# A change to a kernel

A Trainium2 kernel in raw Bass. Each change is traced through the code before it is run; then its result is given, and at the end why.

## The inputs

From the reference program:

~~~python
D_MODEL = 1024
BATCH = 1
SEQ = 256
DEPTH = 1
GRID_W = 64
CTX_LEN = 256
D_MIX = D_MODEL
RET_DIM = 64
RET_WIDTH = D_MIX // 2
RET_HEADS = RET_WIDTH // RET_DIM
RWKV_DIM = 64
RWKV_WIDTH = D_MIX - RET_WIDTH
RWKV_HEADS = RWKV_WIDTH // RWKV_DIM
DECAY_LORA = 64
ICLR_LORA = 64
GATE_LORA = 128
CHUNK = 128
CONV_W = 3
N_EXPERTS = 16
EC_CAPACITY = 2
D_EXPERT = D_MODEL
ROPE_BASE = 10000.0
NORM_EPS = 1e-6
RWKV_GN_EPS = 64e-5
RET_COLS = 5 * RET_WIDTH
RWKV_SPLITS = (RWKV_WIDTH, RWKV_WIDTH, RWKV_WIDTH, DECAY_LORA, DECAY_LORA, ICLR_LORA, GATE_LORA, GATE_LORA)
RWKV_COLS = sum(RWKV_SPLITS)
D_IN = RET_COLS + RWKV_COLS
DEPTH_2 = 2
HEAD_DIM = 64
N_MIXERS = 4
GROUP_WIDTH = D_MODEL // N_MIXERS
N_HEADS = GROUP_WIDTH // HEAD_DIM
ROPE_THETA = 10000.0
EPS = 1e-6
Q_BLOCK = 128
NEG_INF = -1e30
NSA_CMP_LEN = 32
NSA_CMP_STRIDE = 16
NSA_SLC_LEN = 64
NSA_TOP_N = 16
NSA_WINDOW = 512
NSA_FORCED_LOCAL = 2
DIFF_HALF = HEAD_DIM // 2
MLSTM_CHUNK = 64
MLSTM_CONV = 4
def setup_inputs(seed=0):
    out = dict(first_inputs(seed))
    for name, value in second_inputs(seed + 1).items():
        if name != "x":
            out[name + "_2"] = value
    return out
def setup_inputs(seed=0):
    import zlib
    import numpy as np
    out = dict(_drawn_inputs(seed))
    spreads = {}
    factors = {'rwkv_lnx_b': 5.495,
     'diff_norm_2': 5.199,
     'mlstm_conv_b_2': 4.265,
     'mlstm_norm_2': 7.881,
     'norm_ffn_2': 3.16,
     'nsa_cmp_pos_2': 3.262}
    for name, (base, spread) in spreads.items():
        noise = np.random.default_rng([zlib.crc32(name.encode()), seed]).standard_normal(out[name].shape)
        drawn = base * np.exp(spread * noise) if base else spread * noise
        out[name] = jnp.asarray(drawn.astype(out[name].dtype))
    for name, factor in factors.items():
        out[name] = (out[name] * factor).astype(out[name].dtype)
    return out
~~~

## The kernel

This version passes the check below. Parts that the changes do not touch are left out, as marked.

~~~python
from contextlib import ExitStack
import numpy as np
import concourse.bass as bass
from concourse import mybir
ALU = mybir.AluOpType
ACT = mybir.ActivationFunctionType
AX = mybir.AxisListType.X
F32 = mybir.dt.float32
P = 128
D = 1024
T = 256
KT = D // P
TT = T // P
NB = 5
NX = 4
SLOT = 4096
# ... lines 17 to 23 left out
NE = 16
CAP = 2 * T // NE
STREAM = (
# ... lines 27 to 30 left out
    + [("w_moe", i) for i in range(6 * NE)]
# ... lines 32 to 35 left out
for _l in range(2):
    STREAM += [("w_in_2", 7 * _l + i) for i in range(7)] + [("w_out_2", 2 * _l + i) for i in range(2)]
    for _i in range(FCH):
        STREAM += [("w_gate_2", FCH * _l + _i), ("w_up_2", FCH * _l + _i)]
    STREAM += [("w_down_2", FCH * _l + _i) for _i in range(FCH)]
class Arena:
    def __init__(self, nc, words):
        self.t = nc.alloc_sbuf_tensor("arena", [P, words], F32)
        self.low, self.high = 0, words
    def view(self, at, shape):
        n = int(np.prod(shape))
        v = self.t[:, at:at + n]
        names = "abcd"[:len(shape)]
        if len(shape) > 1:
            v = v.rearrange(f"p ({' '.join(names)}) -> p {' '.join(names)}",
                            **{names[i]: shape[i] for i in range(len(shape))})
        return v
    def keep(self, *shape):
        at = self.low
        self.low += int(np.prod(shape))
        assert self.low <= self.high, (self.low, self.high)
        return self.view(at, shape)
    def temp(self, *shape):
        self.high -= int(np.prod(shape))
        assert self.low <= self.high, (self.low, self.high)
        return self.view(self.high, shape)
class WeightStream:
    def __init__(self, nc, arrays):
        self.arrays = arrays
        self.ring = nc.alloc_sbuf_tensor("weight_ring", [P, NB, SLOT], F32)
        self.landed = [nc.alloc_semaphore(f"weights_landed_{i}") for i in range(NB + NX)]
        self.used = nc.alloc_semaphore("weight_slot_used")
        self.loaded = 0
# ... lines 69 to 75 stand in the diff
        for n in range(len(STREAM)):
            if n < first:
                place.append(n % NB)
            elif n < end:
                at = (n - first) % turns
                place.append((first + at) % NB if at < NB else at)
            else:
                place.append((first + n - end) % NB)
        self.place = place
        self.before = [max((m for m in range(n) if place[m] == place[n]), default=-1) for n in range(len(STREAM))]
        self.count = [place[:n + 1].count(place[n]) for n in range(len(STREAM))]
    def slot(self, n):
        at = self.place[n]
# ... lines 89 to 99 stand in the diff
    def await_landed(self, engine, n):
        engine.wait_ge(self.landed[self.place[n]], 16 * self.count[n])
    def take(self, pe):
        n = self.read
        pe.wait_ge(self.landed[self.place[n]], 16 * self.count[n])
        self.read += 1
        return self.slot(n).rearrange("p (k n) -> p k n", n=512)
def chain(engine, sem):
    count = [0]
    def link(instruction):
        instruction.then_inc(sem, 1)
        count[0] += 1
        engine.wait_ge(sem, count[0])
    return link
def keep_busy(nc, K, bank, count):
    for _ in range(count):
        nc.tensor.matmul(K.ps[:, bank, :], K.ident, K.ident.unsqueeze(1).broadcast_to([P, 4, P]),
                         start=True, stop=True, skip_group_check=True)
def partial_modulation(nc, K, bank, cond, w, bias, used):
    for k in range(4):
        if k == 0:
            nc.tensor.matmul(bank[0:32], K.ones[0:1, 0:32], bias, start=True, stop=False, tile_position=(0, 0),
# ... lines 122 to 139 left out
def modulate_and_norm(nc, K):
    A, W = K.A, K.W
    top = A.high
    x_ctx, x_lat = A.temp(TT, D), A.temp(TT, D)
    h = A.temp(2 * TT, D)
# ... lines 145 to 148 left out
    brow = A.temp(2 * D)
    gmod, shift = A.temp(KT, 2), A.temp(KT, 2)
    sumsq, rstd, ms, root = (A.temp(4) for _ in range(4))
    columns = [i for name, i in STREAM[:4]]
# ... lines 153 to 156 left out
    with nc.cleanup_on_exit():
        in_small, in_x, ones_set = K.sem("conditioning_landed"), K.sem("x_landed"), K.sem("ones_set")
        silu_done, cond_ready, sel_ready = K.sem("silu_done"), K.sem("cond_ready"), K.sem("sel_ready")
# ... lines 160 to 164 left out
        with nc.Block() as block:
            @block.sync
            def _(sp):
                sp.dma_start(cT, K.dram["cT"]).then_inc(in_small, 16)
                sp.dma_start(brow[0:1, :], K.dram["b_mod"][:, 0:2 * D]).then_inc(in_small, 16)
# ... lines 170 to 174 left out
                W.load_to(sp, NB)
                W.load_ahead(sp, 4)
            @block.gpsimd
            def _(pool):
                nc.gpsimd.memset(K.ones, 1.0).then_inc(ones_set, 1)
# ... lines 180 to 185 left out
            def _(pe):
# ... lines 187 to 195 left out
                def combine(c):
# ... lines 197 to 199 left out
                    for b in range(4):
                        last = nc.tensor.matmul(K.ps[:, 2 + c % 2, 2 * b:2 * b + 2], part[:, c % 2, P * b:P * b + P], K.sel,
# ... lines 202 to 215 left out
                pe.wait_ge(sel_ready, 1)
# ... lines 217 to 224 left out
                keep_busy(nc, K, 0, 2)
# ... lines 226 to 228 left out
            def _(act):
# ... lines 230 to 241 left out
                for j in range(4):
                    nc.scalar.activation(h[:, j, :], tile(j), ACT.Square, accum_out=sumsq[:, j:j + 1]).then_inc(squares, 1)
# ... lines 244 to 260 left out
            def _(dve):
# ... lines 262 to 278 left out
                for s in range(2):
                    nc.vector.tensor_copy(cond[:, :, 16 * s:16 * s + 16],
                                          cT[:, KT * s:KT * s + KT].unsqueeze(2).broadcast_to([P, KT, 16])).then_inc(cond_ready, 1)
                nc.vector.tensor_reduce(K.sel, K.ident.rearrange("p (k i c) -> p i c k", i=2, c=16)[:, :, 0, :], AX,
                                        ALU.add).then_inc(sel_ready, 1)
                dve.wait_ge(squares, 4)
                nc.vector.tensor_scalar(ms, sumsq, 1.0 / D, EPS, ALU.mult, ALU.add).then_inc(ms_ready, 1)
# ... lines 286 to 305 left out
    A.high = top
def project_and_retain(nc, K):
    A, W = K.A, K.W
    low, high = A.low, A.high
# ... lines 310 to 333 left out
    with nc.cleanup_on_exit():
# ... lines 335 to 341 left out
        rooted, inverted, spread_made, folded = K.sem("rooted"), K.sem("inverted"), K.sem("spread_made"), K.sem("folded")
        y_read = K.sem("y_read")
        with nc.Block() as block:
# ... lines 345 to 357 left out
            def _(pe):
                slot = [-1, None]
# ... lines 360 to 398 left out
                def scores(b):
# ... lines 400 to 402 left out
                    for i in range(2):
                        rows = slice(HD * i, HD * i + HD)
# ... lines 405 to 479 left out
            def _(act):
# ... lines 481 to 486 left out
                for b in range(4):
                    act.wait_ge(y_made, b + 1)
                    if b >= 2:
                        act.wait_ge(folded, b - 1)
# ... lines 491 to 497 left out
            def _(dve):
# ... lines 499 to 521 left out
                def keep_state(d):
                    link(nc.vector.tensor_tensor(q_dec[:, d], qT, q_decay[:, d], ALU.mult))
                    dve.wait_ge(state_made, d + 1)
                    nc.vector.tensor_tensor(state[:, d], K.ps[:, 4 + d, :].rearrange("p (b v) -> p b v", v=P),
                                            K.head_ones.unsqueeze(1).broadcast_to([P, 4, P]), ALU.mult).then_inc(state_kept, 1)
# ... lines 527 to 547 left out
                def finish(b):
# ... lines 549 to 553 left out
                    nc.vector.tensor_tensor(K.mixT[:, b, :], n[:, 0:T], n[:, T:2 * T], ALU.add).then_inc(folded, 1)
# ... lines 555 to 596 left out
    A.low, A.high = low, high
def project_and_prepare(nc, K):
    A, W = K.A, K.W
    NS = T // C
    K.rwkv_low = A.low
    K.w0, K.w2, K.a2 = A.keep(H), A.keep(512), A.keep(512)
    K.g2 = A.keep(2, 512)
    K.vecs = A.keep(4, 4)
    K.dup_vecs = A.keep(2, H)
    K.masks = A.keep(6, C)
    K.pair_masks = A.keep(2, 2 * C)
    K.reset = A.keep(2, T)
    K.stateT = A.keep(H, HD)
    K.twice = A.keep(P)
    K.fold = K.twice[:, 0:HD]
    K.gn_eps = A.keep(1)
    K.dup_low = A.low
    da, dbk, tot = K.da, K.dbk, K.tot = A.keep(H, T), A.keep(H, NS, 2 * C), A.keep(4, H)
    K.dr = K.prod = None
# ... lines 616 to 628 left out
    with nc.cleanup_on_exit():
# ... lines 630 to 636 left out
        early_in, late_in, cleared, folded = (K.sem(n) for n in ("early_landed", "late_landed", "cleared", "folded"))
        middle_ready = K.sem("middle_ready")
        with nc.Block() as block:
            @block.sync
            def _(sp):
                early = ((K.a2[0:HD, :], "rwkv_a2"), (K.vecs, "rwkv_vecs"), (K.w2, "rwkv_w2"), (K.w0, "rwkv_w0"))
# ... lines 643 to 657 left out
            def _(pe):
                slot = [None]
# ... lines 660 to 686 left out
                def double(p):
                    if p == 0:
                        pe.wait_ge(folded, 2)
# ... lines 690 to 693 left out
                    place = lambda i, q, rows: K.ps[rows, 2 + 2 * i + q // 2, T * (q % 2):T * (q % 2) + T]
# ... lines 695 to 781 left out
            def _(dve):
# ... lines 783 to 828 left out
                for i in range(2):
                    nc.vector.tensor_tensor(K.twice[:, HD * i:HD * i + HD], K.ident[:, 0:HD], K.ident[:, HD:P],
                                            ALU.add).then_inc(folded, 1)
# ... lines 832 to 857 left out
    A.high = top
    A.high += KT * 2 * T
def rwkv_prepare_stage(nc, K, s):
    A = K.A
    lat = s == LAT
    NS = T // C
    K.dup_low = A.low
    K.dar = A.keep(2, H, T)
    K.da, K.dr = K.dar[:, 0], K.dar[:, 1]
    K.dbk = A.keep(H, NS, 2 * C)
    K.prod_low = A.low
    K.prod = A.keep(4, T) if lat else None
    K.tot = A.keep(4, H)
# ... lines 871 to 887 left out
    with nc.cleanup_on_exit():
# ... lines 889 to 902 left out
        with nc.Block() as block:
# ... lines 904 to 910 left out
            def _(pool):
# ... lines 912 to 917 left out
                nc.gpsimd.tensor_tensor(K.scale2, K.second[:, KT:2 * KT], K.ones[:, 0:KT], ALU.add).then_inc(one_added, 1)
# ... lines 919 to 921 left out
            def _(pe):
# ... lines 923 to 960 left out
                def double(p):
# ... lines 962 to 970 left out
                    place = lambda i, q, rows: K.ps[rows, bank + 2 * i + q // 2, T * (q % 2):T * (q % 2) + T]
# ... lines 972 to 1119 left out
    A.high = top
# ... lines 1121 to 1126 left out
def rwkv_chunks_stage(nc, K, s):
    A = K.A
    lat = s == LAT
    if lat:
        K.y = A.temp(H, T)
# ... lines 1132 to 1154 left out
    nth = {step: n + 1 for e in steps for n, step in enumerate(steps[e])}
# ... lines 1156 to 1164 left out
    with nc.cleanup_on_exit():
        done = {e: K.sem(f"c{s}_{e}_done") for e in steps}
        dve_step, pool_step = K.sem(f"c{s}_dve_step"), K.sem(f"c{s}_pool_step")
        def waiter(engine):
            reached = {}
            def after(name, i):
                if (name, i) in nth:
                    e = engine_of(name)
                    if nth[name, i] > reached.get(e, 0):
                        reached[e] = nth[name, i]
                        engine.wait_ge(done[e], nth[name, i])
            return after
        with nc.Block() as block:
            @block.tensor
            def _(pe):
# ... lines 1180 to 1190 left out
                for name, i in steps["pe"]:
# ... lines 1192 to 1263 left out
                    elif name == "y1":
# ... lines 1265 to 1271 left out
                        if i == NS - 1:
                            keep_busy(nc, K, 0, 2)
# ... lines 1274 to 1279 left out
                    else:
                        if i == NS - 1:
                            keep_busy(nc, K, 0, 2)
# ... lines 1283 to 1286 left out
                                last = nc.tensor.matmul(K.ps[half[d], bank_of["S"][0], HD * h:HD * h + HD], pairs[:, third, d, h, 0:HD], sav[:, par, d, h, :],
                                                        start=True, stop=True, skip_group_check=True)
                    last.then_inc(done["pe"], 1)
                keep_busy(nc, K, 0, 1)
            @block.scalar
            def _(act):
                after = waiter(act)
                for name, i in steps["act"]:
# ... lines 1295 to 1305 left out
                    elif name == "Etv":
# ... lines 1307 to 1309 left out
                        for d in range(2):
                            rows = half[1 - d]
                            last = nc.scalar.activation(sav[rows, par, d], heads(K.ps[rows, bank_of["tv"][0], :]), ACT.Copy)
# ... lines 1313 to 1333 left out
            def _(pool):
                after = waiter(pool)
                link = chain(pool, pool_step)
                for name, i in steps["pool"]:
                    par = i % 2
                    if name[:2] == "st":
# ... lines 1340 to 1344 left out
                        last = nc.gpsimd.tensor_tensor(to, to, K.fold.unsqueeze(1).broadcast_to([P, 4, C]), ALU.add)
# ... lines 1346 to 1355 left out
            def _(dve):
                after = waiter(dve)
                link = chain(dve, dve_step)
                for name, i in steps["dve"]:
                    par, third = i % 2, i % 3
                    if name[:2] == "Er":
                        per = 512 // wide
                        which = slice(per * int(name[2]), per * int(name[2]) + per)
# ... lines 1364 to 1366 left out
                        for d in range(2):
                            seen = K.pair_masks[:, d, 0:wide].unsqueeze(1).broadcast_to([P, per, wide])
# ... lines 1369 to 1375 left out
                    elif name[:2] == "Ax":
                        g = int(name[2])
                        cols = slice(256 * g, 256 * g + 256)
# ... lines 1379 to 1390 left out
                    else:
                        after("S", i)
                        st = K.stateT
                        link(nc.vector.tensor_tensor(st, st, heads(K.ps[:, bank_of["S"][0], :]), ALU.add))
                        last = nc.vector.tensor_tensor(st, st, K.tot[:, i, :].unsqueeze(2).broadcast_to([P, H, HD]), ALU.mult)
                    last.then_inc(done["dve"], 1)
    A.high = top
    if not lat:
        A.low = K.dup_low
def rwkv_context(nc, K):
    rwkv_chunks_stage(nc, K, CTX)
def rwkv_latent(nc, K):
    rwkv_prepare_stage(nc, K, LAT)
    K.A.high = K.below_latent_v
    rwkv_chunks_stage(nc, K, LAT)
def outputs(nc, K):
    A, W = K.A, K.W
    y, prod, v = K.y, K.prod, K.rvT[:, LAT]
    end = A.t.shape[1]
    A.low = K.rwkv_low
    K.x = A.keep(TT, D)
    K.gt2 = A.keep(D)
    K.base = A.low
    K.h2 = A.keep(TT, D)
    after_h2 = A.low
    sq, bonus = A.keep(H, T), A.keep(4, T)
    x_in, gt1 = A.keep(TT, D), A.keep(D)
# ... lines 1418 to 1428 stand in the diff
    half = (slice(0, HD), slice(HD, P))
    part_bank = (0, 2, 1, 3)
    var_bank, gate_bank, fold_bank = (4, 6, 4, 6), (5, 7, 5, 7), (4, 6)
    mixed = lambda t: K.ps[:, 2 * t:2 * t + 2, :].rearrange("p a b -> p (a b)")
    with nc.cleanup_on_exit():
        mean_made, centred, squared, var_made, rooted, rstd_ready, rstd_used, z_ready, folded = (
            K.sem("o_" + n) for n in ("mean_made", "centred", "squared", "var_made", "rooted", "rstd_ready",
                                      "rstd_used", "z_ready", "folded"))
# ... lines 1437 to 1447 left out
        with nc.Block() as block:
            @block.sync
            def _(sp):
                for n, at in enumerate((2, 5)):
                    sp.dma_start(rows[:, n, :], K.dram["b_mod"][0, D * at:D * at + D].partition_broadcast(P)).then_inc(rows_in, 16)
                    sp.dma_start(gains[:, n, :], K.dram["norm_gains"][2 * n + 1, :].partition_broadcast(P)).then_inc(rows_in, 16)
                sp.dma_start(K.wr, K.dram["w_router"]).then_inc(router_in, 16)
# ... lines 1455 to 1462 stand in the diff
            def _(pe):
                def partial(m):
                    partial_columns(nc, K, K.ps[:, part_bank[m], :], W.take(pe), W.used if m else None).then_inc(part_made, 1)
                def combine(m):
                    pe.wait_ge(part_kept, m + 1)
                    nc.tensor.matmul(K.ps[:, part_bank[m], :], K.sel[:, 1:2].broadcast_to([P, P]), part[:, m, :],
# ... lines 1469 to 1481 left out
                def fold(m):
                    pe.wait_ge(z_ready, 2 + 2 * m)
# ... lines 1484 to 1488 left out
                    last.then_inc(folded, 1)
# ... lines 1490 to 1501 left out
                def route(t):
                    pe.wait_ge(h2T_kept, t + 1)
                    pe.wait_ge(h2T_copied, t + 1)
                    for k in range(KT):
                        last = nc.tensor.matmul(K.ps[:, 0, NE * t:NE * t + NE], h2T[:, k, P * t:P * t + P], wr_scaled[:, k, :],
# ... lines 1507 to 1532 left out
                first, second = range(4), range(4, KT)
                w0 = W.take(pe)
                pe.wait_ge(gate_read, 1)
                product(w0, 0, 0, first).then_inc(W.used, 1)
                variance(2)
                pe.wait_ge(z_ready, 1)
                gates(2)
                pe.wait_ge(gate_read, 2)
                product(w0, 0, 1, first)
                variance(3)
                pe.wait_ge(z_ready, 2)
# ... lines 1544 to 1546 left out
                product(w1, 1, 0, first)
                fold(0)
                pe.wait_ge(gate_read, 4)
                product(w1, 1, 1, first)
# ... lines 1551 to 1561 left out
                turn(0)
                pe.wait_ge(router_in, 32)
                pe.wait_ge(wr_ready, 1)
                for k in range(KT):
                    nc.tensor.matmul(K.ps[:, 0, 0:TT * NE], K.shift2[:, k:k + 1].broadcast_to([P, P]),
# ... lines 1567 to 1572 stand in the diff
            def _(pool):
                pool.wait_ge(router_in, 32)
                nc.gpsimd.tensor_tensor(wr_scaled, K.wr, K.scale2.unsqueeze(2).broadcast_to([P, KT, NE]),
                                        ALU.mult).then_inc(wr_ready, 1)
                pool.wait_ge(rows_in, 64)
                for n in range(2):
                    pool.wait_ge(gate_read, 2 * n + 2)
                    both = part[:, 2 * n:2 * n + 2, :].rearrange("p a b -> p (a b)")
                    nc.gpsimd.tensor_tensor(rows[:, n, :], rows[:, n, :], both, ALU.add).then_inc(biased, 1)
                    pool.wait_ge(biased, n + 1)
                    if n == 0:
                        nc.gpsimd.tensor_tensor(gt1, rows[:, 0, :], gains[:, 0, :], ALU.mult).then_inc(gt1_ready, 1)
                pool.wait_ge(z_ready, 4)
                nc.gpsimd.tensor_tensor(K.gt2, rows[:, 1, :], gains[:, 1, :], ALU.mult)
            @block.scalar
            def _(act):
# ... lines 1589 to 1613 left out
                for t in range(TT):
                    act.wait_ge(mix_made, t + 1)
                    nc.scalar.activation(junk[:, t, :], mixed(t), ACT.Square, accum_out=sums[:, t:t + 1]).then_inc(mix_squared, 1)
# ... lines 1617 to 1619 left out
                    nc.scalar.activation(junk[:, t, :], K.x[:, t, :], ACT.Square, accum_out=sums[:, 2 + t:3 + t]).then_inc(mix_squared, 1)
                    act.wait_ge(mean_ready, 2 * t + 2)
                    nc.scalar.activation(scales[:, 2 + t:3 + t], ms[:, 2 + t:3 + t], ACT.Sqrt).then_inc(root_ready, 1)
                    if t == 1:
                        nc.scalar.activation(part[:, 0, 0:1], K.ones[:, 0:1], ACT.Exp)
# ... lines 1625 to 1628 left out
            def _(dve):
# ... lines 1630 to 1643 left out
                for n in range(4):
# ... lines 1645 to 1658 left out
                    last.then_inc(z_ready, 1)
                for m in range(2):
                    dve.wait_ge(folded, m + 1)
                    nc.vector.tensor_tensor(K.mixT[:, 4 + 2 * m:6 + 2 * m, :], wide(fold_bank[m]), bonus[:, 2 * m:2 * m + 2, :],
                                            ALU.add).then_inc(fold_kept, 1)
                def inverse_root(n, at):
                    dve.wait_ge(mix_squared, n + 1)
                    nc.vector.tensor_scalar(ms[:, at:at + 1], sums[:, at:at + 1], 1.0 / D, EPS, ALU.mult, ALU.add).then_inc(mean_ready, 1)
# ... lines 1667 to 1679 left out
    A.low = after_h2
    A.high = end
def route_and_experts(nc, K):
    A, W = K.A, K.W
    top = A.high
    sums, ms, root = A.keep(4), A.keep(2), A.keep(2)
    xsT = A.keep(2, KT, 4 * CAP)
    scatter_to = A.keep(2, 4, T)
# ... lines 1688 to 1698 stand in the diff
    y, junk = K.h2, gu
# ... lines 1700 to 1706 stand in the diff
    down_made, parts_kept, y_made, y_squared = K.sem("down_made"), K.sem("parts_kept"), K.sem("y_made"), K.sem("y_squared")
    ones_sqrt = K.sem("ones_sqrt")
    ms_ready, rooted, x_ready = K.sem("ms_ready"), K.sem("rooted"), K.sem("x_ready")
    K.x_ready, K.place_free = (x_ready, {1: 1, 0: 2}), (y_made, NE + 1)
    strip = lambda j: slice(CAP * j, CAP * j + CAP)
    GROUPS = NE // 4
    spot = lambda q, d: K.ps[:, d % 4, 0:P] if q == 0 else K.ps[:, 6 + d // 4, P * (d % 4):P * (d % 4) + P]
    gathered_by = lambda q, d: d + 1 if q == 0 else KT + 2 * (q - 1) + d // 4 + 1
    wide_bank = lambda q, t: t if q == 0 else 6 + t
    def sync(sp):
        W.load_ahead(sp, 6 * NE)
# ... lines 1718 to 1726 stand in the diff
                if q == 0 or d % 4 == 3:
                    last.then_inc(gathered, 1)
        def widen(q):
            for t in range(TT):
# ... lines 1731 to 1734 left out
        def scatter(e):
# ... lines 1736 to 1738 left out
            for t in (1, 0):
                for n in range(2):
                    last = nc.tensor.matmul(K.ps[:, 2 * t + n, :], scatter_to[:, e // 4 % 2, e % 4, P * t:P * t + P],
                                            parts[:, n, :], start=(e == 0), stop=(e == NE - 1))
                if e == NE - 1 and t == 1:
                    last.then_inc(y_made, 1)
            last.then_inc(y_made, 1)
        keep_busy(nc, K, 1, 1)
# ... lines 1747 to 1749 left out
        last.then_inc(affT_made, 1)
        keep_busy(nc, K, 1, 8)
        pe.wait_ge(slot_ready, 1)
        for t in range(TT):
# ... lines 1754 to 1765 stand in the diff
                for j in range(4):
                    last = nc.tensor.matmul(K.ps[strip(j), 4, :], xsT[:, e // 4 % 2, k, strip(e % 4)],
                                            ws[j][:, k, :], start=(k == 0), stop=(k == KT - 1),
                                            skip_group_check=True)
# ... lines 1770 to 1783 left out
            ahead = e // 4 + 1
            if ahead < GROUPS and e % 4 == 0:
                gather(ahead)
            if ahead < GROUPS and e % 4 == 1:
                widen(ahead)
            wd = [W.take(pe) for _ in range(2)]
            pe.wait_ge(hid_ready, e + 1)
# ... lines 1791 to 1797 stand in the diff
                for i in range(2):
                    for j in range(4):
                        k = 2 * j + i
                        last = nc.tensor.matmul(K.ps[strip(j), 6 + n, :], hidT[:, k // 4, k % 4, :],
                                                wd[n][:, k, :], start=(i == 0), stop=(i == 1),
                                                skip_group_check=True)
            last.then_inc(down_made, 1)
            pe.wait_ge(down_made, e + 1)
            nc.tensor.nop().then_inc(W.used, 2)
            if e == 0:
                widen(0)
        scatter(NE - 1)
# ... lines 1810 to 1816 stand in the diff
        def keep_wide(q):
            for t in range(TT):
                act.wait_ge(wide_made, 2 * q + t + 1)
                nc.scalar.activation(scatter_to[:, q % 2, :, P * t:P * t + P],
                                     K.ps[:, wide_bank(q, t), :].rearrange("p (k t) -> p k t", t=P),
                                     ACT.Copy).then_inc(wide_kept, 1)
        act.wait_ge(maxed, 1)
        for t in range(TT):
            nc.scalar.activation(aff[:, t, :], K.ps[:, 0, NE * t:NE * t + NE], ACT.Exp, bias=top8[:, t:t + 1],
                                 accum_out=total[:, t:t + 1]).then_inc(expd, 1)
        act.wait_ge(affT_made, 1)
        nc.scalar.activation(affT[experts_row, :], K.ps[experts_row, 5, 0:T], ACT.Copy).then_inc(affT_kept, 1)
        keep_gathered(0)
        for e in range(NE):
            act.wait_ge(gu_turned, e + 1)
            turned = K.ps[:, 5, :].rearrange("p (c j t) -> p j c t", j=4, t=CAP)
            nc.scalar.activation(gate, turned[:, 0:2], ACT.Silu).then_inc(gated, 1)
            if e == NE - 1:
                nc.scalar.activation(root, K.ones[:, 0:2], ACT.Sqrt).then_inc(ones_sqrt, 1)
            ahead = e // 4 + 1
            if ahead < GROUPS and e % 4 == 0:
                keep_gathered(ahead)
            if ahead < GROUPS and e % 4 == 1:
                keep_wide(ahead)
# ... lines 1841 to 1849 left out
        for n, t in enumerate((1, 0)):
            act.wait_ge(y_made, NE + n)
            nc.scalar.activation(y[:, t, :], K.ps[:, 2 * t:2 * t + 2, :].rearrange("p a b -> p (a b)"), ACT.Square,
                                 accum_out=sums[:, t:t + 1]).then_inc(y_squared, 1)
            act.wait_ge(ms_ready, n + 1)
            nc.scalar.activation(root[:, t:t + 1], ms[:, t:t + 1], ACT.Sqrt).then_inc(rooted, 1)
    def vector(dve, norm_next):
        link = chain(dve, dve_step)
        rows = experts_row
        nc.vector.tensor_reduce(top8, K.ps[:, 0, 0:TT * NE].rearrange("p (t e) -> p t e", e=NE), AX, ALU.max,
                                negate=True).then_inc(maxed, 1)
        dve.wait_ge(expd, 2)
        link(nc.vector.reciprocal(total, total))
        nc.vector.tensor_tensor(aff, aff, total.unsqueeze(2).broadcast_to([P, TT, NE]),
                                ALU.mult).then_inc(aff_ready, 1)
        dve.wait_ge(aff_ready, 1)
        dve.wait_ge(affT_kept, 1)
# ... lines 1867 to 1892 stand in the diff
                                         aff[:, t, :].unsqueeze(2).broadcast_to([P, NE, CAP]), ALU.mult))
        def widen(q):
            for t in range(TT):
                if q:
                    dve.wait_ge(wide_made, 2 * (q - 1) + t + 1)
                w = weighted[:, t, P * q:P * q + P].rearrange("p (e c) -> p e c", c=CAP)
                nc.vector.tensor_copy(spread[:, t].rearrange("p e (r c) -> p e r c", c=CAP),
                                      w.unsqueeze(2).broadcast_to([P, 4, 4, CAP])).then_inc(wide_ready, 1)
        widen(0)
        for e in range(NE):
# ... lines 1903 to 1909 left out
            turned = K.ps[:, 5, :].rearrange("p (c j t) -> p j c t", j=4, t=CAP)
# ... lines 1911 to 1913 left out
        for n, t in enumerate((1, 0)):
            dve.wait_ge(y_squared, n + 1)
            nc.vector.tensor_scalar(ms[:, t:t + 1], sums[:, t:t + 1], 1.0 / D, EPS, ALU.mult, ALU.add).then_inc(ms_ready, 1)
# ... lines 1917 to 1923 left out
    A.high = top
    A.low = K.base
    return sync, tensor, scalar, vector
def mixing(nc, K, layer):
    A, W = K.A, K.W
    A.low = K.base
    top = A.high
# ... lines 1931 to 1933 left out
    o = A.temp(TT, D)
    h = K.mixT.rearrange("p k t -> p (k t)").rearrange("p (t d) -> p t d", d=D)
# ... lines 1936 to 1954 left out
    lam_init = 0.8 - 0.6 * float(np.exp(-0.3 * layer))
# ... lines 1956 to 1985 left out
    for n, name in enumerate(items):
        if name in late:
            banks.append((late[name],))
            held.append([at["o3"]] if name == "o2" else [])
            continue
# ... lines 1991 to 1995 left out
    late_takers = sorted(set(turn_of.values()))
# ... lines 1997 to 2013 left out
    K.x_ready = (x_ready, {0: 1, 1: 2})
# ... lines 2015 to 2035 left out
    def turn_input(pe, place, t):
        pe.wait_ge(h_ready, place + 1)
        for q in range(2):
            for k in range(4):
                c = P * (4 * q + k)
                last = nc.tensor.transpose(K.ps[:, 4 - 2 * place + q, P * k:P * k + P], h[:, t, c:c + P], K.ident)
# ... lines 2042 to 2044 left out
    def norm_to_h(dve, link, place, t):
        dve.wait_ge(squared, place + 1)
        nc.vector.tensor_scalar(ms[:, t:t + 1], sums[:, t:t + 1], 1.0 / D, EPS, ALU.mult, ALU.add).then_inc(ms_ready, 1)
        dve.wait_ge(xrooted, place + 1)
# ... lines 2049 to 2052 left out
    def tensor(pe, turn_next):
        slot = [-1, None]
        def kept(name):
            pe.wait_ge(took[by(name)], ordinal[at[name]])
        def job(n, bank, ks):
            s, kind, b, width, dst = jobs[n]
            first = s != slot[0]
# ... lines 2060 to 2086 left out
        def item(name):
# ... lines 2088 to 2105 left out
            elif name in ("mq0", "mq1"):
                i = int(name[2])
                pe.wait_ge(uc_ready, once)
                for b in range(2):
                    for j in range(2):
                        rows = slice(HD * j, HD * j + HD)
# ... lines 2112 to 2118 left out
            elif name[:2] == "qk":
# ... lines 2120 to 2122 left out
                for head in range(4):
                    rows = slice(HD * (head % 2), HD * (head % 2) + HD)
# ... lines 2125 to 2137 left out
        def score(u):
# ... lines 2139 to 2143 left out
            if kind == "diff":
                pe.wait_ge(rotated, rot_count["bk"])
                for b in range(2):
                    for s in range(2):
                        rows = slice(32 * (2 * i + s), 32 * (2 * i + s) + 32)
                        last = nc.tensor.matmul(K.ps[:, s, T * b:T * b + n], zT[rows, 6 + b, q], zT[rows, 8 + b, 0:n],
                                                start=True, stop=True, tile_position=(32 * (2 * i + s), 0))
            elif kind == "mlstm":
                pe.wait_ge(d_ready, once)
                for head in range(4):
                    for k in range(t + 1):
                        place = T * (head // 2) + P * k
# ... lines 2156 to 2158 left out
            else:
# ... lines 2160 to 2163 left out
                for head in range(4):
                    rows = slice(HD * (head % 2), HD * (head % 2) + HD)
# ... lines 2166 to 2265 left out
    def scalar(act):
# ... lines 2267 to 2287 left out
        def exps(u):
# ... lines 2289 to 2291 left out
            for j in range(4):
# ... lines 2293 to 2295 left out
                else:
                    last = nc.scalar.activation(s, s, ACT.Exp, bias=nmax[:, u % 2, j:j + 1],
                                                accum_out=z[:, u % 2, j:j + 1])
# ... lines 2299 to 2301 left out
        def keep(u):
# ... lines 2303 to 2309 left out
            else:
                count = maps(u) * (t + 1)
# ... lines 2312 to 2316 left out
        def norm(place, t):
            act.wait_ge(x_in, x_at[t])
            nc.scalar.activation(h[:, t, :], K.x[:, t, :], ACT.Square, accum_out=sums[:, t:t + 1]).then_inc(squared, 1)
            act.wait_ge(ms_ready, place + 1)
            nc.scalar.activation(xroot[:, t:t + 1], ms[:, t:t + 1], ACT.Sqrt).then_inc(xrooted, 1)
        def keep_turned(place, t):
            act.wait_ge(t_made, 2 * place + 2)
# ... lines 2324 to 2341 left out
        for u in range(NU):
# ... lines 2343 to 2351 left out
            if u == 4:
# ... lines 2353 to 2358 left out
                nc.scalar.activation(fa, fa, ACT.Ln, bias=K.ones[:, 0:1]).then_inc(f_ln, 1)
# ... lines 2360 to 2364 left out
    def vector(dve, meanwhile, norm_next):
        link = chain(dve, dve_step)
        def rotate(name):
# ... lines 2368 to 2372 left out
            nc.vector.tensor_tensor(t, K.ps[:, banks[n][0], :].rearrange("p (b t) -> p b t", b=2),
                                    sin.unsqueeze(1).broadcast_to(wide), ALU.mult).then_inc(took["dve"], 1)
# ... lines 2375 to 2487 left out
        def cut_blocks():
            dve.wait_ge(took["act"], ordinal[at["j11"]])
            for i in range(2):
                for a in range(2):
                    rows = slice(HD * a, HD * a + HD)
                    view = zT[rows, 2 + i, 16 * a:16 * a + 240].rearrange("p (n l) -> p l n", l=16)
# ... lines 2494 to 2496 left out
        def scale_turned(place, t):
            dve.wait_ge(t_made, 2 * place + 1)
            nc.vector.tensor_tensor(hT[:, 0:4, P * t:P * t + P], K.ps[:, 4 - 2 * place, :].rearrange("p (k t) -> p k t", t=P),
                                    gain[:, 0:4].unsqueeze(2).broadcast_to([P, 4, P]), ALU.mult).then_inc(t_scaled, 1)
# ... lines 2501 to 2567 left out
    A.high = top
    return sync, tensor, scalar, vector, turn_first, norm_first
def feed_forward(nc, K, layer):
    A, W = K.A, K.W
    A.low = K.base
# ... lines 2573 to 2576 left out
    first, u2, u3 = A.temp(2, 256), A.temp(2, 256), A.temp(2, 256)
# ... lines 2578 to 2588 left out
    START = STREAM.index(("w_gate_2", FCH * layer))
    names = ("m1", "m6", "m5", "m7", "m2", "m4", "m3")
    early = [("m1", 1), ("m1", 0), ("m2", 0), ("m2", 1)]
# ... lines 2592 to 2607 left out
    K.x_ready, K.place_free = (x_ready, {1: 1, 0: 2}), (y_made, 7)
# ... lines 2609 to 2627 left out
    def norm_to_h(dve, link, t):
        dve.wait_ge(squared, t + 1)
        nc.vector.tensor_scalar(ms[:, t:t + 1], sums[:, t:t + 1], 1.0 / D, EPS, ALU.mult, ALU.add).then_inc(ms_ready, 1)
# ... lines 2631 to 2747 left out
    def scalar(act):
        def norm(t):
            act.wait_ge(x_in, x_at[t])
            nc.scalar.activation(h[:, t, :], K.x[:, t, :], ACT.Square, accum_out=sums[:, t:t + 1]).then_inc(squared, 1)
# ... lines 2752 to 2759 left out
        def keep_first(u):
# ... lines 2761 to 2764 left out
            nc.scalar.activation(first[:, u % 2, 0:n], K.ps[:, a, 0:n], ACT.Copy).then_inc(first_kept, 1)
# ... lines 2766 to 2784 left out
        nc.scalar.activation(root[:, 2:4], K.ones[:, 0:2], ACT.Sqrt).then_inc(ones_sqrt, 1)
# ... lines 2786 to 2788 left out
        if last_layer:
            act.wait_ge(ones_sqrt, once)
            for n, t in enumerate((1, 0)):
                act.wait_ge(x_ready, n + 1)
                nc.scalar.activation(final[:, t, :], K.x[:, t, :], ACT.Square, accum_out=sums[:, 2 + t:3 + t]).then_inc(squared, 1)
                act.wait_ge(ms_ready, 3 + n)
                nc.scalar.activation(root[:, 2 + t:3 + t], ms[:, 2 + t:3 + t], ACT.Sqrt).then_inc(rooted, 1)
    def block_sum(dve, v, n):
        if v >= UNITS + FCH:
            return
        slot = START + v
        to = block_sums[:, v % 2]
        if n == 0:
            W.await_landed(dve, slot)
            if v >= 2:
                dve.wait_ge(made, 7 * (v - 1) if v <= UNITS + 1 else 7 * UNITS + v - UNITS - 1)
        if v < UNITS:
            view = lambda ap: ap.rearrange("p (k n f) -> p k n f", n=2, f=P)[:, :, 0:pairs(v), :]
# ... lines 2807 to 2812 left out
        else:
            view = lambda ap: ap.rearrange("p (n d) -> p n d", d=512)[:, 0:pairs(v), :]
# ... lines 2815 to 2827 left out
    def vector(dve, norm_next=None):
        link = chain(dve, dve_step)
        def unit(u):
# ... lines 2831 to 2836 left out
            nc.vector.tensor_tensor(u2[:, par, 0:n], bank(1), first[:, par, 0:n], ALU.add).then_inc(took, 1)
# ... lines 2838 to 2840 left out
            nc.vector.tensor_tensor(u3[:, par, 0:n], bank(1), first[:, par, 0:n], ALU.add).then_inc(took, 1)
# ... lines 2842 to 2853 left out
            nc.vector.tensor_tensor(to[1], bank(1), first[:, par, 0:n], ALU.add).then_inc(took, 1)
# ... lines 2855 to 2871 left out
        def scale_turned(t):
            dve.wait_ge(t_made, 2 * t + 1)
            nc.vector.tensor_tensor(hT[:, 0:4, P * t:P * t + P], K.ps[:, 4 + 2 * t, :].rearrange("p (k t) -> p k t", t=P),
                                    gain[:, 0:4].unsqueeze(2).broadcast_to([P, 4, P]), ALU.mult).then_inc(t_scaled, 1)
# ... lines 2876 to 2895 left out
        await_y = lambda name: dve.wait_ge(y_made, TAIL_ORDER.index(name) + 1)
# ... lines 2897 to 2908 left out
        def finish(n, t):
            dve.wait_ge(squared, 3 + n)
            nc.vector.tensor_scalar(ms[:, 2 + t:3 + t], sums[:, 2 + t:3 + t], 1.0 / D, EPS, ALU.mult, ALU.add).then_inc(ms_ready, 1)
# ... lines 2912 to 2928 left out
    A.high = top
# ... lines 2930 to 2932 left out
        parts, K.both = [], {}
# ... lines 2934 to 2965 left out
    K = Kept()
    K.nc, K.dram, K.out = nc, dram, out
    K.A = Arena(nc, 127 * 256)
    K.W = WeightStream(nc, dram)
    K.out_stored = nc.alloc_semaphore("out_stored")
    K.ps = nc.alloc_psum_tensor("psum", [P, 8, 512], F32)
    A = K.A
    K.ident = A.keep(P)
    K.ones = A.keep(P)
    K.head_ones = A.keep(P)
    K.sel = A.keep(2)
    K.mixT = A.keep(KT, T)
    K.glT = A.keep(2, T)
    K.conv = A.keep(16, 3)
    K.gains = K.glT[:, 0, 0:4 * KT].rearrange("p (n k) -> p n k", k=KT)
    column = lambda n, count: K.conv.rearrange("p a b -> p (a b)")[:, KT * n:KT * (n + count)]
    K.silu, K.second, K.scale2 = column(0, 1), column(1, 2), column(3, 1)
    K.shift2 = K.second[:, 0:KT]
    K.rvT = A.temp(2, 4, T)
    K.below_latent_v = A.high + 4 * T
    K.rT = A.temp(4, T)
    K.rkT = A.temp(4, 2 * T)
    K.wlT = A.temp(2 * T)
    K.alT = A.temp(2 * T)
    K.hT = A.temp(KT, 2 * T)
    for n, stage in enumerate(STAGES):
        K.stage = n + 1
        stage(nc, K)
class Kept:
    stage = 0
    both = {}
    def sem(self, name):
        return self.nc.alloc_semaphore(f"stage{self.stage}_{name}")
# ... lines 2999 to 3084 left out
def tables():
# ... lines 3086 to 3127 left out
    t["places"] = np.tile(np.arange(CAP) + 1, (P, 1))
    return {k: np.ascontiguousarray(v, dtype=np.float32) for k, v in t.items()}
def kernel(**inputs):
# ... lines 3131 to 3133 left out
    arrays, dram = {}, {}
    for name, a in layout(inputs).items():
        a = np.ascontiguousarray(a)
        arrays[f"in_{name}"] = a
        dram[name] = nc.dram_tensor(f"in_{name}", a.shape, mybir.dt.from_np(a.dtype), kind="ExternalInput").ap()
# ... lines 3139 to 3142 left out
~~~

## The check

Each version is built for the chip and then run in the instruction-level simulator with its race detector on. The run must end, and the outputs must be finite and agree with the reference within bounds. A version can fail by a data race, a semaphore race, a deadlock, NaN or inf, wrong values, a read of memory that it has not written, or a refusal by the build. The simulator fills memory that was never written with NaN and refuses most reads of bytes that still belong to an earlier tile. The race detector takes semaphore waits and drains, with what follows from them, as order. Queue order serves between TensorE's matmuls and transposes, except in the row-tile case below; on another engine it does not order a compute instruction's write after an earlier compute instruction's read, whatever the distance. It also counts as data races, when nothing orders them, two engines on one PSUM bank and 32-partition quadrant, reads included; two matmuls from different row tiles of one tiling mode into one bank and quadrant; and two Pool instructions in which different Q7 cores both read or both write the same 16 partitions, the cores being counted from each operand's start partition. A wait on an engine's compute instruction covers its earlier compute instructions. Most reads of SBUF or PSUM bytes last written under another tensor's name are refused, padding included.

## Change 1, to the kernel above

~~~diff
--- before.py
+++ after.py
@@ -69,7 +69,8 @@
         self.read = 0
         self.reads_to = 0
         self.extra = None
-        first = STREAM.index(("w_moe", 0))
+        self.early = set()
+        first = self.first_expert = STREAM.index(("w_moe", 0))
         end = first + 6 * NE
         turns = NB + NX
         place = []
@@ -89,11 +90,18 @@
         return self.ring[:, at, :] if at < NB else self.extra[:, at - NB, :]
     def load_to(self, sp, end):
         for n in range(self.loaded, min(end, len(STREAM))):
+            self.loaded = n + 1
+            if n in self.early:
+                continue
             if self.before[n] >= 0:
                 sp.wait_ge(self.used, self.before[n] + 1)
             name, i = STREAM[n]
             sp.dma_start(self.slot(n), self.arrays[name][i]).then_inc(self.landed[self.place[n]], 16)
-            self.loaded = n + 1
+    def load_early(self, sp, n):
+        assert self.before[n] < 0 and self.place[n] >= NB
+        name, i = STREAM[n]
+        sp.dma_start(self.slot(n), self.arrays[name][i]).then_inc(self.landed[self.place[n]], 16)
+        self.early.add(n)
     def load_ahead(self, sp, n):
         self.reads_to += n
         self.load_to(sp, self.reads_to + NB)
@@ -1418,11 +1426,14 @@
     K.wr, wr_scaled = A.keep(KT, NE), A.keep(KT, NE)
     assert A.low <= K.prod_low
     junk = sq.rearrange("p h t -> p (h t)").rearrange("p (t d) -> p t d", d=D)
+    assert A.high >= end - SLOT + D
+    A.high = end - SLOT
     part, rows, gains, mix = A.temp(4, 512), A.temp(2, D), A.temp(2, D), A.temp(TT, D)
+    assert A.high >= end - NX * SLOT + SLOT
+    A.high = end - NX * SLOT
+    W.extra = A.view(A.high, (NX, SLOT))
+    places = A.temp(CAP)
     sums, ms, scales = A.temp(4), A.temp(4), A.temp(4)
-    assert A.high >= end - NX * SLOT
-    A.high = end - NX * SLOT
-    places = A.temp(CAP)
     h2T = K.mixT
     pair = lambda ap, n: ap[:, 2 * n:2 * n + 2]
     wide = lambda n: K.ps[:, n, :].rearrange("p (h t) -> p h t", t=T)
@@ -1455,8 +1466,12 @@
                 sp.dma_start(places, K.dram["places"]).then_inc(router_in, 16)
                 sp.dma_start(x_in, K.dram["x"].rearrange("(t p) d -> p t d", p=P)).then_inc(x_in_landed, 16)
                 W.load_ahead(sp, 4)
+                W.load_early(sp, W.first_expert + NB)
                 sp.wait_ge(g_made, 4)
                 sp.dma_start(K.gains, K.dram["layer_gain_columns"]).then_inc(gains_in, 16)
+                sp.wait_ge(folded, 2)
+                sp.wait_ge(z_ready, 4)
+                W.load_early(sp, W.first_expert + NB + NX - 1)
                 W.load_ahead(sp, 2)
                 sp.wait_ge(gains_in, 16)
             @block.tensor
@@ -1567,6 +1582,7 @@
                                      K.wr[:, k, :].unsqueeze(1).broadcast_to([P, TT, NE]),
                                      start=(k == 0), stop=False, skip_group_check=True)
                 route(0)
+                keep_busy(nc, K, 1, 3)
                 turn(1)
                 route(1).then_inc(logits, 1)
             @block.gpsimd
@@ -1688,11 +1704,11 @@
     W.extra = A.temp(NX, SLOT)
     places = A.temp(CAP)
     aff = A.temp(TT, NE)
-    best, room = A.temp(CAP), A.temp(2)
+    best = A.temp(CAP)
     sel, weighted = (K.mixT[:, 4 * i:4 * i + 4, :].rearrange("p (t a) d -> p t (a d)", t=TT) for i in range(2))
     spread = A.temp(2, 4, P)
     top8, total = A.temp(TT), A.temp(TT)
-    affT, above, equal, nth = (A.temp(T) for _ in range(4))
+    affT, above, nth, _ = (A.temp(T) for _ in range(4))
     left = A.temp(2, T)
     gu, parts = A.view(A.high, (512,)), A.view(A.high + 512, (2, 512))
     gate, hidT = A.temp(2, 4, CAP), A.temp(2, 4, CAP)
@@ -1700,7 +1716,7 @@
     experts_row = slice(0, NE)
     maxed, expd, aff_ready = K.sem("maxed"), K.sem("expd"), K.sem("aff_ready")
     affT_made, affT_kept, slot_ready, slot_made = (K.sem(n) for n in ("affT_made", "affT_kept", "slot_ready", "slot_made"))
-    sel_ready, gathered, gather_kept = K.sem("sel_ready"), K.sem("gathered"), K.sem("gather_kept")
+    sel_ready, gathered, gather_kept, gather_taken = (K.sem(n) for n in ("sel_ready", "gathered", "gather_kept", "gather_taken"))
     wide_ready, wide_made, wide_kept, dve_step = (K.sem(n) for n in ("wide_ready", "wide_made", "wide_kept", "dve_step"))
     gu_made, gu_kept, gu_turned, gated, hid_ready = (K.sem(n) for n in (
         "gu_made", "gu_kept", "gu_turned", "gated", "hid_ready"))
@@ -1718,9 +1734,10 @@
     def tensor(pe):
         def gather(q):
             cols = slice(P * q, P * q + P)
+            pe.wait_ge(sel_ready, 4 if q else 2)
             for d in range(KT):
                 if q == 0 and d >= 4:
-                    pe.wait_ge(gather_kept, d - 3)
+                    pe.wait_ge((gather_kept, gather_taken)[d % 2], (d - 4) // 2 + 1)
                 for t in range(TT):
                     last = nc.tensor.matmul(spot(q, d), K.h2[:, t, P * d:P * d + P], sel[:, t, cols],
                                             start=(t == 0), stop=(t == 1), skip_group_check=True)
@@ -1754,12 +1771,12 @@
             last = nc.tensor.transpose(K.ps[:, 6, NE * t:NE * t + NE], nth[experts_row, P * t:P * t + P],
                                        K.ident[experts_row, experts_row])
         last.then_inc(slot_made, 1)
-        pe.wait_ge(sel_ready, 2)
         gather(0)
         for e in range(NE):
             ws = [W.take(pe) for _ in range(4)]
             if e % 4 == 0:
-                pe.wait_ge(gather_kept, KT * (e // 4 + 1))
+                pe.wait_ge(gather_kept, KT * (e // 4) + KT // 2)
+                pe.wait_ge(gather_taken, KT // 2)
             if e:
                 pe.wait_ge(gu_kept, e)
             for k in range(KT):
@@ -1791,7 +1808,7 @@
             if e:
                 pe.wait_ge(parts_kept, e)
             if ahead < GROUPS and e % 4 == 0:
-                pe.wait_ge(gather_kept, KT * (ahead + 1))
+                pe.wait_ge(gather_kept, KT * ahead + KT // 2)
             if ahead < GROUPS and e % 4 == 1:
                 pe.wait_ge(wide_kept, 2 * ahead + 2)
             for n in range(2):
@@ -1810,7 +1827,7 @@
         keep_busy(nc, K, 7, 8)
     def scalar(act):
         def keep_gathered(q):
-            for d in range(KT):
+            for d in range(0, KT, 2) if q == 0 else range(KT):
                 act.wait_ge(gathered, gathered_by(q, d))
                 nc.scalar.activation(xsT[:, q % 2, d, :], spot(q, d), ACT.Identity,
                                      bias=K.shift2[:, d:d + 1], scale=K.scale2[:, d:d + 1]).then_inc(gather_kept, 1)
@@ -1867,26 +1884,26 @@
         among = affT
         for n in range(4):
             link(nc.vector.max(best[rows, 8 * n:8 * n + 8], among[rows]))
-            if n < 3:
-                link(nc.vector.match_replace(left[rows, n % 2, :], best[rows, 8 * n:8 * n + 8], among[rows], -1.0))
-                among = left[:, n % 2, :]
-        least = best[rows, CAP - 1:CAP]
-        nc.vector.tensor_scalar(equal[rows], affT[rows], least, None, ALU.is_equal)
-        link(nc.vector.tensor_scalar(above[rows], affT[rows], least, 0.0, ALU.is_gt, ALU.add, accum_out=room[rows, 0:1]))
-        link(nc.vector.tensor_scalar(room[rows, 1:2], room[rows, 0:1], -1.0, float(CAP), ALU.mult, ALU.add))
+            link(nc.vector.match_replace(left[rows, n % 2, :], best[rows, 8 * n:8 * n + 8], among[rows], -1.0))
+            among = left[:, n % 2, :]
+        link(nc.vector.tensor_scalar(above[rows], among[rows], 0.0, None, ALU.is_lt))
         ones = K.ones[rows, 0:1].broadcast_to([NE, T])
-        link(nc.vector.tensor_tensor_scan(nth[rows], ones, equal[rows], 0.0, ALU.mult, ALU.add))
-        link(nc.vector.scalar_tensor_tensor(equal[rows], nth[rows], room[rows, 1:2], equal[rows], ALU.is_le, ALU.mult))
-        link(nc.vector.tensor_tensor(above[rows], above[rows], equal[rows], ALU.add))
         link(nc.vector.tensor_tensor_scan(nth[rows], ones, above[rows], 0.0, ALU.mult, ALU.add))
         nc.vector.tensor_tensor(nth[rows], nth[rows], above[rows], ALU.mult).then_inc(slot_ready, 1)
         dve.wait_ge(slot_made, 1)
-        for t in range(TT):
-            nc.vector.tensor_tensor(sel[:, t, :].rearrange("p (e c) -> p e c", c=CAP),
-                                    K.ps[:, 6, NE * t:NE * t + NE].unsqueeze(2).broadcast_to([P, NE, CAP]),
-                                    places.unsqueeze(1).broadcast_to([P, NE, CAP]),
-                                    ALU.is_equal).then_inc(sel_ready, 1)
-        dve.wait_ge(sel_ready, 2)
+        for these in (slice(0, 4), slice(4, NE)):
+            count = these.stop - these.start
+            for t in range(TT):
+                nc.vector.tensor_tensor(sel[:, t, :].rearrange("p (e c) -> p e c", c=CAP)[:, these],
+                                        K.ps[:, 6, NE * t:NE * t + NE][:, these].unsqueeze(2).broadcast_to([P, count, CAP]),
+                                        places.unsqueeze(1).broadcast_to([P, count, CAP]),
+                                        ALU.is_equal).then_inc(sel_ready, 1)
+            if these.start == 0:
+                for d in range(1, KT, 2):
+                    dve.wait_ge(gathered, gathered_by(0, d))
+                    nc.vector.tensor_scalar(xsT[:, 0, d, :], spot(0, d), K.scale2[:, d:d + 1], K.shift2[:, d:d + 1],
+                                            ALU.mult, ALU.add).then_inc(gather_taken, 1)
+        dve.wait_ge(sel_ready, 4)
         for t in range(TT):
             link(nc.vector.tensor_tensor(weighted[:, t, :].rearrange("p (e c) -> p e c", c=CAP),
                                          sel[:, t, :].rearrange("p (e c) -> p e c", c=CAP),
~~~

### Trace

1. Hunks in order.
- `WeightStream.__init__`: adds `early` and `first_expert`.
- `load_to`: skips early entries. New `load_early` issues a DMA into an extra slot.
- `outputs` arena: `part`, `rows`, `gains`, `mix`, `sums`, `ms`, `scales` move, and `W.extra` is set.
- `outputs` sync: two early loads, with waits on `folded` and `z_ready`.
- `outputs` PE: `keep_busy(nc, K, 1, 3)` writes bank 1.
- Route arena: `room` and `equal` go, `_` stands in.
- New semaphore `gather_taken`; `sel_ready` now reaches 4.
- PE gather and expert waits get new counts. ACT keeps only even d for q=0.
- DVE: a fourth `match_replace`, selection by `is_lt`, `sel` in two parts, and odd d evacuated on DVE.

2. Places of the early loads. With turns = 9, n = first+5 has at = 5, so place 5, extra[0]. n = first+8 has place 8, extra[3]. Both have `before` = -1 and place >= 5, so the assert holds. `count` is 1 for each, so readers wait for 16, and each DMA gives 16. Is either issued twice? Outputs ends with `reads_to` = first, so `load_to` reaches first+4 only. Later the loop meets 5 and 8 in `early`, sets `loaded` and continues. Each is issued once.

3. Arena in words: end = 127*256 = 32512. `rvT` takes 2048, giving 30464; `below_latent_v` = 31488; K.y (8*256) brings high to 29440. The first assert needs 32512-4096+1024 = 29440, which is equal, so it holds. Then high = 28416, and four buffers of 2048 give 20224. The second assert needs 32512-12288 = 20224, equal again. extra[0] is 16128..20224 and extra[3] is 28416..32512. The moved buffers fill exactly extra[1] and extra[2].

4. Does extra[0] hit something live in outputs? `rwkv_low` is 128*3+2+2048+512+48 = 2994. The keeps (2048+1024+2048+2048+1024+2048+1024+256 = 11520) end at 14514. K.prod needs a place: `dup_low` = 2994+3881 = 6875 (C = 64, as `K.fold` broadcast to [P, 4, C] shows), `dar` 4096 and `dbk` 4096 give `prod_low` = 15067, prod to 16091, tot to 16123. Everything ends below 16128, so the early DMA is clear of it.

5. The small temps are less comfortable: places 16096..16128, sums 16092, ms 16088..16092, scales 16084..16088. So ms and scales share up to seven words with the end of prod, 16084..16091. Before, they sat near 21240. Is prod read after they are written? Printed writes of ms are in `inverse_root`, after `mix_squared`, thus after `mix_made`; scales follow `mean_ready`. The mix needs products over `mixT`, whose rows 4..7 need `bonus`, the result that prod feeds. So printed writes come after prod's use through PE and DVE waits. Lines that read prod are left out; the dependency still puts them first, unless an unseen line uses ms early.

6. extra[3] covers y and v. SP waits `folded` >= 2 and `z_ready` >= 4. `fold(1)` on PE waits for z_ready 4 and increments on its last matmul, so reads of z by PE are done. DVE's z_ready 4 covers its earlier instructions. `bonus` is consumed immediately after the z loop, with no printed work between, so its multiply with v stands before or within that loop. The lines making bonus are left out. ACT's reads of y for squares feed variance and hence z. The order is transitive.

7. Can the SP waits deadlock? `load_ahead(sp, 4)` has already loaded up to first+2, which includes the two w_out blocks that PE takes. `fold(1)` needs nothing later from SP: the delayed `load_ahead(sp, 2)` only brings expert blocks first+3 and first+4. No cycle.

8. `keep_busy(nc, K, 1, 3)` after `route(0)`: bank 1 held mixed(0). `route(0)` waits `h2T_kept` and `h2T_copied` >= 1, and h2 for tile 0 comes from the mixed(0) reads. Even if `turn(0)` used bank 1, both evacuations are waited for. Logits are in bank 0, whose open accumulation is untouched because `first_mm` clears only its own bank, as the Trainium skill's PSUM page states.

9. Route arena: `W.extra` again starts at 16128 and places at 16096, so both match outputs. aff 16064, best 16032, spread 15008, top8/total 15004, four of 256 give 13980, left 13468. gu and parts span 13468..15004, exactly left plus the four. gate and hidT end at 12956; keeps end at 8114+8+2048+2048 = 12218. It fits. gu overwrites left only after gu_made, which follows slot_ready through PE.

10. Top-32: rounds write left[0], left[1], left[0], left[1], each linked. After n=3 `among` = left[1] with 32 entries at -1.0. Softmax values are never negative, so `is_lt` 0 marks exactly those 32. The scan and multiply give slots 1..32 in token order, as before. Are ties a trap? Earlier rounds already relied on replacing one occurrence per maximum; dropping the equality step keeps 32 in all. No printed line uses `room` or `equal` later.

11. Gather q=0: `spot` is bank d%4. PE at d=4 waits kept>=1 (d=0 read), d=5 taken>=1 (d=1), d=6 kept>=2 (d=2), d=7 taken>=2 (d=3). These are the right evacuations. ACT reads banks 0 and 2, DVE 1 and 3, PE never the same one meanwhile. `gathered_by(0, d)` = d+1 matches one increment per d.

12. `sel`: part one writes experts 0..3, columns 0..127, sel_ready 2; gather(0) reads just those. Part two writes 128..511 and is disjoint. DVE waits for gathered, which PE produces without sel_ready 4, so no cycle. Part two reads bank 6; PE uses 0..3, then 4 and 5 before gather(1), which is the first writer of bank 6 and waits sel_ready 4, and this closes that conflict.

13. Counts: ACT gives 4 for q=0, then 8 each: 12, 20, 28. PE asks KT*(e//4)+4: 4, 12, 20, 28; for ahead, 12, 20, 28. taken reaches 4 and stays. At q=2 ACT overwrites odd d written by DVE; PE had waited for `gather_taken` and its later `gathered` orders ACT. DVE's `tensor_scalar` has one PSUM input and two fp32 pointer scalars, as the Trainium skill's VectorE page permits; scale2 and shift2 were complete in the outputs stage, since PE and Pool used them there.

14. `weighted` waits for sel_ready 4, so it reads finished data. The riskiest new access is the early DMA over y and v, closed by `sp.wait_ge(folded, 2)` with `sp.wait_ge(z_ready, 4)`; the ms/prod overlap ranks second, closed by the mix's dependence on bonus. No fault was found on the printed lines, and the forecast is a pass.

Verdict before the run: it passes the check (chance of passing: 82 in 100).

### Result

The version passed the check. It also gave the right result on a Trainium2 chip.

## Why change 1 passed

A near version failed with a data race:

~~~text
RaceCondition: Single-core race (core 0)
READ(arena) without proper synchronization with prior op WRITE(arena) which is Activation instruction #334, but this READ is only synchronized with Activation instructions through #332.
Prior Instruction I-10483 : ACT Activation out=[dt.float32@arena_set+14748:[[32512, 128], [1, 512]]] in=[dt.float32@psum_set+3584:[[4096, 128], [1, 512]], 0, 1, 0] func=ActivationFunctionType.Copy  update:S[stage8_parts_kept]++1
[cut]
~~~

From that version to this one:

~~~diff
--- before.py
+++ after.py
@@ -1709,5 +1709,5 @@
     spread = A.temp(2, 4, P)
     top8, total = A.temp(TT), A.temp(TT)
-    affT, above, nth = (A.temp(T) for _ in range(3))
+    affT, above, nth, _ = (A.temp(T) for _ in range(4))
     left = A.temp(2, T)
     gu, parts = A.view(A.high, (512,)), A.view(A.high + 512, (2, 512))
~~~

The most fragile place is the route arena, where `gu` and `parts` are views laid over `left` and the buffers above it. With `affT, above, nth, _ = (A.temp(T) for _ in range(4))`, `top8` and `total` begin at word 15004, the four buffers reach down to 13980, and `left` to 13468. `gu` then takes 13468..13980 and `parts` 13980..15004, which ends exactly where `total` begins. The unused fourth buffer replaces the space of the removed `equal`.

The near version has `range(3)`. `left` starts at 13724, so `parts` covers 14236..15260 and its second half starts at 14748. The message shows that ACT write: `arena_set+14748`, 512 words, update `stage8_parts_kept`. It runs over `total`, `top8` (15004..15008) and the first 252 words of `spread` (15008..16032), which is still in use: PE calls `widen(0)` only after expert 0's down products, and later groups follow. The message cuts off the reader; it is likely a TensorE read of `spread` in `widen`.

The deciding rule comes from the check's statement and the message: a read of bytes that another engine wrote earlier must be ordered after that write by semaphore waits or drains, with what follows from them. In the passing version no such wait is needed there, because the bytes are disjoint.

The trace in hindsight. The forecast was right. Step 9 decided it: its "left plus the four" recounts as 512 + 1024 = 1536 words, exactly `gu` plus `parts`, and the near version's address 14748 agrees with the same arena sum less one 256-word buffer. 

Step 5 is incomplete: `tot` (16091..16123) also lies under `places`, `sums` and one word of `ms`. Steps 5, 6 and 8 rested on left-out lines (users of `prod` and `bonus`, and `turn`), and the w_out claim of step 7 did too. Step 10 leaned on earlier rounds for ties. The pass settles these doubts for the simulator, and the correct chip run supports the values.

To carry over. When a temporary is removed from an arena in which hand-placed views span several neighbours, re-add the words under each view and compare its end with the next live buffer, since the arena's own assert does not see `A.view`.
